# A change to a kernel

A Trainium2 kernel in raw Bass. Each change is traced through the code before it is run; then its result is given, and at the end why.

## The inputs

From the reference program:

~~~python
D_MODEL = 1024
BATCH = 1
SEQ = 512
DEPTH = 1
N_HEADS = 8
HEAD_DIM = 64
V_DIM = 2 * HEAD_DIM
QK_WIDTH = N_HEADS * 2 * HEAD_DIM
ATTN_WIDTH = N_HEADS * V_DIM
Q_BLOCK = 128
SSM_WIDTH = D_MODEL // 2
SSM_GROUP = 16
SSM_GROUPS = SSM_WIDTH // SSM_GROUP
SSM_STATE = 64
DT_MIN = 1e-3
DT_MAX = 1e-1
D_FF = 4 * D_MODEL
N_BUCKETS = 32
MAX_DISTANCE = 128
EPS = 1e-6
IN_WIDTH = 2 * QK_WIDTH + ATTN_WIDTH + SSM_WIDTH + 2 * D_MODEL
SPLITS = [QK_WIDTH, 2 * QK_WIDTH, 2 * QK_WIDTH + ATTN_WIDTH,
          2 * QK_WIDTH + ATTN_WIDTH + SSM_WIDTH,
          2 * QK_WIDTH + ATTN_WIDTH + SSM_WIDTH + D_MODEL]
kernel_name = 'hybrid_diffattn_s5_gated_block'
~~~

The reference program's inputs, by name, type and shape:

~~~text
x: float32 [1, 512, 1024]
g_mix: float32 [1, 1024]
w_in: float32 [1, 1024, 5632]
lambda_q1: float32 [1, 64]
lambda_k1: float32 [1, 64]
lambda_q2: float32 [1, 64]
lambda_k2: float32 [1, 64]
subln_g: float32 [1, 128]
rel_bias: float32 [32, 8]
ssm_a_re: float32 [1, 32, 64]
ssm_a_im: float32 [1, 32, 64]
ssm_log_dt: float32 [1, 32]
ssm_b_re: float32 [1, 32, 64, 16]
ssm_b_im: float32 [1, 32, 64, 16]
ssm_c_re: float32 [1, 32, 16, 64]
ssm_c_im: float32 [1, 32, 16, 64]
ssm_d: float32 [1, 512]
w_glu: float32 [1, 512, 2048]
w_out: float32 [1, 1024, 1024]
g_mlp: float32 [1, 1024]
w1: float32 [1, 1024, 4096]
w2: float32 [1, 4096, 1024]
g_final: float32 [1024]
~~~

## The kernel

This version passes the check below. Parts that the changes do not touch are left out, as marked.

~~~python
import math
from contextlib import ExitStack
import numpy as np
import concourse.bass as bass
from concourse import mybir
from concourse.alu_op_type import AluOpType as ALU
ACT = mybir.ActivationFunctionType
F32 = mybir.dt.float32
F32R = mybir.dt.float32r
P = 128
SEQ, D_MODEL = 512, 1024
N_HEADS, HEAD_DIM, V_DIM = 8, 64, 128
SSM_WIDTH, SSM_GROUP, SSM_GROUPS, SSM_STATE = 512, 16, 32, 64
D_FF = 4096
N_BUCKETS, MAX_DISTANCE = 32, 128
EPS = 1e-6
LAM_INIT = 0.8 - 0.6 * math.exp(-0.3 * 0)
MASKED = -1e30
TOK = SEQ // P
KT = D_MODEL // P
UT = SSM_WIDTH // P
PAIRS = SSM_GROUPS // 2
HALF = SEQ // 2
BIAS_W = 640
BLOCKS = N_HEADS * TOK
RING = 4
U_SSM, U_V, U_GA, U_QK, U_GS, U_GLU, U_OUT, U_MLP = 0, 4, 12, 20, 36, 44, 52, 60
N_UNITS = U_MLP + 64
COL_Q, COL_K, COL_V, COL_U, COL_GA, COL_GS = 0, 1024, 2048, 3072, 3584, 4608
B_SCORE, B_WT, B_O, B_QK, B_Y, B_BU, B_T = 0, 2, 3, 4, 5, 6, 4
def bucket_onehot():
    rel = SEQ - 1 - np.arange(BIAS_W)
    n = np.maximum(rel, 0)
    exact = N_BUCKETS // 2
    large = exact + (np.log(np.maximum(n, 1).astype(np.float32) / np.float32(exact)).astype(np.float32)
                     / np.float32(math.log(MAX_DISTANCE / exact)) * np.float32(N_BUCKETS - exact)).astype(np.int32)
    bucket = np.where(n < exact, n, np.minimum(large, N_BUCKETS - 1))
    return ((bucket[None, :] == np.arange(N_BUCKETS)[:, None]) & (rel >= 0)[None, :]).astype(np.float32)
def build(nc, x, g_mix, w_in, lambda_q1, lambda_k1, lambda_q2, lambda_k2, subln_g, rel_bias,
# ... lines 40 to 43 left out
    at = {"next": base}
    def sb(name, shape, dt=F32, offset=None):
        size = 4 * int(np.prod(shape[1:]))
        if offset is None:
            offset = at["next"]
            at["next"] += (size + 31) // 32 * 32
        at[name] = offset
        return nc.alloc_sbuf_tensor_at(name, list(shape), dt, offset=offset)
    def sem(name):
        return ctx.enter_context(nc.semaphore(name))
    ident = sb("ident", [P, P])
# ... lines 55 to 59 left out
    mixA = sb("mixA", [P, TOK, D_MODEL])
    V = sb("V", [P, TOK, D_MODEL])
    uT = sb("uT", [P, UT, SEQ])
    E_re = sb("E_re", [P, PAIRS, HALF])
    BT = sb("BT", [P, 2, 2, UT, P])
    CT = sb("CT", [P, PAIRS, 2, 2, 32])
# ... lines 66 to 77 left out
    cols = sb("cols", [P, 2 * KT + UT])
# ... lines 79 to 82 left out
    rstd = sb("rstd", [P, 3, TOK])
# ... lines 84 to 93 left out
    assert at["next"] <= nc.sbuf_usable_end, (at["next"], nc.sbuf_usable_end)
    pt = at["qT"]
    prm = sb("prm", [PAIRS, 20, P], offset=pt)
    b_nat = sb("b_nat", [P, 2, PAIRS, SSM_GROUP], offset=pt + 10240)
    c_nat = sb("c_nat", [P, 2, UT, 2, SSM_STATE], offset=pt + 12288)
    c_pk = sb("c_pk", [P, 2, PAIRS, SSM_GROUP], offset=pt + 16384)
    oneh = sb("oneh", [N_BUCKETS, BIAS_W], offset=pt + 18432)
    frow = sb("frow", [N_HEADS, BIAS_W], offset=pt + 20992)
    lamv = sb("lamv", [P, 2, 2, HEAD_DIM], offset=at["rt"] + 11264)
    cols_nat = sb("cols_nat", [2 * KT + UT, P], offset=pt + 23552)
    bb = sb("bb", [P, 2, PAIRS, 32], offset=at["rt"])
    bt = sb("bt", [P, 4, PAIRS, SSM_GROUP], offset=at["rt"] + 4096)
    rb = sb("rb", [N_BUCKETS, N_HEADS], offset=at["rt"] + 8192)
    dtt = sb("dtt", [PAIRS, 2, 2], offset=at["rt"] + 8256)
    em = sb("em", [P, 2, PAIRS, HALF // 2], offset=at["mixA"])
    scaled_ident = sb("scaled_ident", [P, TOK, P], offset=at["V"] + 8192)
    mixS = sb("mixS", [P, TOK, D_MODEL], offset=at["V"])
    gT_hi = sb("gT_hi", [P, UT, SEQ], F32R, offset=at["qT"])
    gT_lo = sb("gT_lo", [P, UT, SEQ], F32R, offset=at["bias"])
    zt = sb("zt", [P, 2, SEQ], offset=at["Pm"] + 4096)
    junk = sb("junk", [P, D_MODEL], offset=at["wT"])
    x2 = sb("x2", [P, TOK, D_MODEL], offset=at["E_im"])
    fT_hi = sb("fT_hi", [P, 2, KT, SEQ], F32R, offset=at["mixA"])
    fT_lo = sb("fT_lo", [P, 2, KT, SEQ], F32R, offset=at["mixA"] + 32768)
    fr = sb("fr", [P, 2, SEQ], offset=at["rt"])
    fs = sb("fs", [P, 2, SEQ], offset=at["rt"] + 4096)
    xg = sb("xg", [P, TOK, 512], offset=at["rt"])
    gfin = sb("gfin", [P, D_MODEL], offset=at["st"])
    assert at["fT_lo"] + 32768 <= at["E_im"]
    ps = ctx.enter_context(nc.psum_tensor("ps", [P, 8, 512], F32))
    g1_col, g2_col, d_col = cols[:, 0:KT], cols[:, KT:2 * KT], cols[:, 2 * KT:2 * KT + UT]
    frow_dram = nc.dram_tensor("frow_dram", [N_HEADS, P, BIAS_W], F32, kind="Internal").ap()
    x_in = [sem(f"x_in{t}") for t in range(TOK)]; cols_in = sem("cols_in"); x_again = sem("x_again"); out_stored = sem("out_stored")
    consts_in = sem("consts_in"); prm_in = sem("prm_in"); gfin_in = sem("gfin_in")
    frow_out = sem("frow_out"); frow_done = sem("frow_done"); frow_mm = sem("frow_mm")
    bias_in = [sem(f"bias_in{i}") for i in range(2)]
    raw_in = [sem(f"raw_in{i}") for i in range(RING)]
    w_hi_done = sem("w_hi_done"); w_lo_done = sem("w_lo_done"); unit_used = sem("unit_used")
    ident_set = sem("ident_set"); tiles_set = sem("tiles_set")
    x_squared = [sem(f"x_squared{t}") for t in range(TOK)]; x_sq = sem("x_sq"); ms_sum = sem("ms_sum"); scale_ready = sem("scale_ready"); x_rt = sem("x_rt"); x_rstd = sem("x_rstd"); scale_set = sem("scale_set")
    turned = sem("turned"); hT_hi_done = sem("hT_hi_done"); hT_lo_done = sem("hT_lo_done")
    u_copied = sem("u_copied")
    nat_ready = sem("nat_ready"); nat_copied = sem("nat_copied"); nat_added = sem("nat_added")
    gates_done = sem("gates_done"); zt_used = sem("zt_used")
    cols_turned = sem("cols_turned"); cols_copied = sem("cols_copied")
    prep = sem("prep"); lam_dots = sem("lam_dots"); args_ready = sem("args_ready"); prm_ready = sem("prm_ready"); prm_copied = sem("prm_copied"); prep_act = sem("prep_act"); prm_turned = sem("prm_turned")
    table = sem("table"); bb_ready = sem("bb_ready"); bb_turned = sem("bb_turned")
    BT_ready = sem("BT_ready"); c_turned = sem("c_turned"); c_packed = sem("c_packed")
    bu_ready = sem("bu_ready"); bu_read = sem("bu_read"); ssm_step = sem("ssm_step"); states_done = sem("states_done")
    y_ready = sem("y_ready"); y_done = sem("y_done"); gelu_done = sem("gelu_done")
    gT_hi_done = sem("gT_hi_done"); gT_lo_done = sem("gT_lo_done")
    qk_copied = sem("qk_copied")
    score_ready = sem("score_ready"); score_read = sem("score_read"); nmax_ready = sem("nmax_ready")
    exp_done = sem("exp_done"); att_step = sem("att_step"); wT_ready = sem("wT_ready")
    wT_copied = sem("wT_copied"); pv_done = sem("pv_done"); o_squared = sem("o_squared")
    o_gated = sem("o_gated"); rsub_step = sem("rsub_step"); mixed_done = sem("mixed_done")
    f_relu = sem("f_relu"); f_hi_done = sem("f_hi_done")
    f_sq = sem("f_sq"); f_lo_done = sem("f_lo_done"); out_ready = sem("out_ready"); gained = sem("gained")
    NAT_OUT, NAT_END = 2 * TOK, 12 * TOK
    block = ctx.enter_context(nc.Block())
    def col_unit(w, c0):
        return w[:, c0:c0 + P].rearrange("(k p) n -> p k n", p=P)
    def row_unit(w, r0, c0):
        return w[r0:r0 + 2 * P, c0:c0 + 512].rearrange("(k p) n -> p k n", p=P)
    def unit_source(u):
        if u < U_V:
            return col_unit(w_in, COL_U + P * u)
        if u < U_GA:
            return row_unit(w_in, 256 * ((u - U_V) % 4), COL_V + 512 * ((u - U_V) // 4))
        if u < U_QK:
            return row_unit(w_in, 256 * ((u - U_GA) % 4), COL_GA + 512 * ((u - U_GA) // 4))
        if u < U_GS:
            return col_unit(w_in, ((u - U_QK) % 2) * COL_K + P * ((u - U_QK) // 2))
# ... lines 167 to 178 left out
    MLP_ORDER = [("up", 0), ("up", 1), ("down", 0), ("up", 2), ("down", 1), ("up", 3), ("down", 2), ("down", 3)]
# ... lines 180 to 192 left out
    def gate_bank(c, t):
        return B_QK if c == 4 else t
    def turn_bank(g, k):
        return (B_T + k) % 8 if g == 0 else B_T + k % 4
    def wait_rows(eng, c, t):
        if t < TOK - 1:
            eng.wait_ge(nat_ready, (TOK - 1) * c + t + 1)
        else:
            eng.wait_ge(unit_used, last_unit(c) + 1)
    FIRST_D = 4
    def slot_parts(n):
        total = 3 * (PAIRS - FIRST_D)
        return [(FIRST_D + p // 3, p % 3) for p in range(total * n // BLOCKS, total * (n + 1) // BLOCKS)]
    def slot_units(n):
        h, i = n // TOK, n % TOK
        if i % 2 == 0 and h < N_HEADS - 1:
            return [U_QK + 2 * (h + 1) + i // 2 + 2]
        return {BLOCKS - 5: [U_GS + 2], BLOCKS - 1: [U_GS + 4, U_GS + 5]}.get(n, [])
    @block.sync
    def _(sp):
        for t in range(TOK):
            sp.dma_start(mixA[:, t, :], x[0, P * t:P * t + P, :]).then_inc(x_in[t], 16)
        def load_raw(u):
            if u >= RING:
                sp.wait_ge(w_lo_done, u - RING + 1)
            dst = raw[:, u % RING, :]
            src = unit_source(u)
            sp.dma_start(dst.rearrange("p (k n) -> p k n", k=src.shape[1]), src).then_inc(raw_in[u % RING], 16)
        def load_bias(h):
            if h >= 2:
                sp.wait_ge(score_read, 2 * TOK * (h - 1))
            else:
                sp.wait_ge(BT_ready, 4)
                sp.wait_ge(c_packed, 4)
                sp.wait_ge(table, 1)
                sp.wait_ge(frow_done, 16)
            src = bass.AP(frow_dram.tensor, h * P * BIAS_W + P - 1, [[BIAS_W - 1, P], [1, SEQ]])
            sp.dma_start(bias[:, h % 2, :], src).then_inc(bias_in[h % 2], 16)
        for u in range(RING):
            load_raw(u)
        for src, dst in ((ssm_log_dt[0].rearrange("(i two) -> i two", two=2), dtt[:, 0, :]),
                         (ssm_a_re[0].rearrange("(i two) s -> i (two s)", two=2), prm[:, 0, :]),
                         (ssm_a_im[0].rearrange("(i two) s -> i (two s)", two=2), prm[:, 1, :])):
            sp.dma_start(dst, src).then_inc(prm_in, 16)
        for src, dst in ((bass.AP(subln_g.tensor, 0, [[0, P], [1, V_DIM]]), gsub[:, :]),
                         (bass.AP(lambda_q1.tensor, 0, [[0, P], [1, HEAD_DIM]]), lamv[:, 0, 0, :]),
                         (bass.AP(lambda_k1.tensor, 0, [[0, P], [1, HEAD_DIM]]), lamv[:, 0, 1, :]),
                         (bass.AP(lambda_q2.tensor, 0, [[0, P], [1, HEAD_DIM]]), lamv[:, 1, 0, :]),
                         (bass.AP(lambda_k2.tensor, 0, [[0, P], [1, HEAD_DIM]]), lamv[:, 1, 1, :]),
                         (rel_bias, rb[:, :]), (onehot, oneh[:, :]),
                         (ssm_b_re[0].rearrange("(i two) s h -> (two s) i h", two=2), b_nat[:, 0, :, :]),
                         (ssm_b_im[0].rearrange("(i two) s h -> (two s) i h", two=2), b_nat[:, 1, :, :]),
                         (ssm_c_re[0].rearrange("(t g) h s -> (g h) t s", g=8), c_nat[:, 0, :, 0, :]),
                         (ssm_c_re[0].rearrange("(t g) h s -> (g h) t s", g=8), c_nat[:, 0, :, 1, :]),
                         (ssm_c_im[0].rearrange("(t g) h s -> (g h) t s", g=8), c_nat[:, 1, :, 0, :]),
                         (ssm_c_im[0].rearrange("(t g) h s -> (g h) t s", g=8), c_nat[:, 1, :, 1, :])):
            sp.dma_start(dst, src).then_inc(consts_in, 16)
        for u in range(RING, N_UNITS):
            load_raw(u)
            if u == U_GA + 4:
                load_bias(0)
                load_bias(1)
            if U_QK + 6 <= u < U_QK + 6 + 2 * (N_HEADS - 2) and u % 2 == 0:
                load_bias((u - U_QK - 6) // 2 + 2)
            if u == U_OUT:
                sp.wait_ge(y_done, UT)
                for t in range(TOK):
                    sp.dma_start(x2[:, t, :], x[0, P * t:P * t + P, :]).then_inc(x_again, 16)
                sp.dma_start(gfin[:, :], bass.AP(g_final.tensor, 0, [[0, P], [1, D_MODEL]])).then_inc(gfin_in, 16)
        for t in range(TOK):
            sp.wait_ge(out_ready, 2 * t + 2)
            sp.dma_start(out[0, P * t:P * t + P, :], x2[:, t, :]).then_inc(out_stored, 16)
        sp.wait_ge(out_stored, 16 * TOK)
    N_PRM, N_CONST, N_COLS = 3, 13, 3
    STEPS = 12
    def add_states(i, eng, add):
        eng.wait_ge(ssm_step, STEPS * i + 11)
        add(st[:, 0, :], rt[:, 0, :], rt[:, 2, :], ALU.subtract).then_inc(states_done, 1)
        eng.wait_ge(ssm_step, STEPS * i + 12)
        add(st[:, 1, :], st[:, 1, :], rt[:, 3, :], ALU.add).then_inc(states_done, 1)
    @block.gpsimd
    def _(pool):
        nc.gpsimd.memset(ident[:, :], 0.0).then_inc(ident_set, 1)
        nc.gpsimd.memset(eps_t[:, :], EPS).then_inc(tiles_set, 1)
        nc.gpsimd.memset(halfpi[:, :], math.pi / 2).then_inc(tiles_set, 1)
        pool.wait_ge(ident_set, 1)
        nc.gpsimd.affine_select(out=ident[:, :], in_=ident[:, :], compare_op=ALU.not_equal, fill=1.0,
                                base=0, pattern=[[-1, P]], channel_multiplier=1).then_inc(ident_set, 1)
        nc.gpsimd.memset(bb[:, :, :, :], 0.0).then_inc(tiles_set, 1)
        nc.gpsimd.memset(CT[:, :, :, :, :], 0.0).then_inc(tiles_set, 1)
        nc.gpsimd.memset(E_re[:, :, 0:1], 1.0).then_inc(tiles_set, 1)
        nc.gpsimd.memset(E_im[:, :, 0:1], 0.0).then_inc(tiles_set, 1)
        def split_lo(u):
            pool.wait_ge(w_hi_done, u + 1)
            nc.gpsimd.tensor_tensor(w_lo[:, u % RING, :], raw[:, u % RING, :],
                                    w_hi[:, u % RING, :].bitcast(F32), ALU.subtract).then_inc(w_lo_done, 1)
        for u in range(U_QK + 4):
            split_lo(u)
        for n in range(BLOCKS):
            for u in slot_units(n):
                split_lo(u)
            for i, part in slot_parts(n):
                if part == 2 and i < PAIRS - 1:
                    add_states(i, pool, nc.gpsimd.tensor_tensor)
            if n == BLOCKS - 5:
                split_lo(U_GS + 3)
        for u in range(U_GS + 6, N_UNITS):
            split_lo(u)
    @block.scalar
    def _(act):
        def col(src):
            return src.rearrange("(k p) -> k p", p=P)
        for src, dst in ((col(g_mix[0]), cols_nat[0:KT, :]), (col(g_mlp[0]), cols_nat[KT:2 * KT, :]),
                         (col(ssm_d[0]), cols_nat[2 * KT:, :])):
            act.dma_start(dst, src).then_inc(cols_in, 16)
        act.wait_ge(tiles_set, 2)
        nc.scalar.activation(osq[:, 0:1], eps_t[:, :], ACT.Sqrt)
        for t in range(TOK):
            if t % 2 == 0:
                act.wait_ge(x_in[t], 16)
                nc.scalar.activation(V[:, 0, :], mixA[:, t, :], ACT.Square,
                                     accum_out=ms[:, 0, 0, t:t + 1]).then_inc(x_squared[t], 1)
            act.wait_ge(x_squared[t], 1)
            nc.scalar.activation(ms[:, 0, 1, t:t + 1], ms[:, 0, 0, t:t + 1], ACT.Sqrt, bias=eps_t[:, :],
                                 scale=1.0 / D_MODEL).then_inc(x_rt, 1)
        def split_hi(u):
            if u >= N_UNITS:
                return
            act.wait_ge(raw_in[u % RING], 16 * (u // RING + 1))
            if u >= RING:
                act.wait_ge(unit_used, u - RING + 1)
            nc.scalar.activation(w_hi[:, u % RING, :], raw[:, u % RING, :], ACT.Identity).then_inc(w_hi_done, 1)
        def turn_hi(g, k, gain):
            act.wait_ge(turned, KT * g + k + 1)
            kw = {} if gain is None else {"scale": gain[:, k:k + 1]}
            nc.scalar.activation(hT_hi[:, k, :], ps[:, turn_bank(g, k), :], ACT.Identity, **kw).then_inc(hT_hi_done, 1)
        act.wait_ge(cols_turned, 1)
        nc.scalar.activation(cols[:, :], ps[:, 0, 0:2 * KT + UT], ACT.Identity).then_inc(cols_copied, 1)
        split_hi(0)
        act.wait_ge(cols_copied, 1)
        for k in range(KT):
            turn_hi(0, k, g1_col)
            if k == 2:
                split_hi(1)
        for u in range(U_SSM, U_V):
            split_hi(u + 2)
            if u == 0:
                act.wait_ge(prm_in, 16 * N_PRM)
                nc.scalar.activation(dtt[:, 1, :], dtt[:, 0, :], ACT.Exp).then_inc(prep_act, 1)
                act.wait_ge(args_ready, 1)
                nc.scalar.activation(prm[:, 4, :], prm[:, 2, :], ACT.Exp).then_inc(prep_act, 1)
                act.wait_ge(lam_dots, 2)
                nc.scalar.activation(nlam[:, 2:4], nlam[:, 0:2], ACT.Exp).then_inc(prep_act, 1)
            if u == 1:
                act.wait_ge(args_ready, 3)
                nc.scalar.activation(prm[:, 6, :], prm[:, 8, :], ACT.Sin).then_inc(prep_act, 1)
                nc.scalar.activation(prm[:, 5, :], prm[:, 9, :], ACT.Sin, bias=halfpi[0:PAIRS, :],
                                     scale=-1.0).then_inc(prep_act, 1)
            act.wait_ge(unit_used, U_SSM + u + 1)
            nc.scalar.activation(uT[:, u, :], ps[:, 4 + u, :], ACT.Identity).then_inc(u_copied, 1)
        act.wait_ge(frow_out, 2)
        act.dma_start(frow_dram, frow[:, :].unsqueeze(1).to_broadcast([N_HEADS, P, BIAS_W])).then_inc(frow_done, 16)
        def copy_c():
            for ri in range(2):
                act.wait_ge(c_turned, ri + 1)
                for g2 in range(2):
                    rows = slice(64 * g2, 64 * g2 + 64)
                    src = ps[rows, 4 + ri, :].rearrange("p (t j g h) -> p (t j) g h", t=UT, g=2, h=SSM_GROUP)
                    nc.scalar.activation(c_pk[rows, ri, :, :], src[:, :, g2, :], ACT.Identity).then_inc(c_packed, 1)
        def copy_bb(half):
            for n in (2 * half, 2 * half + 1):
                act.wait_ge(bb_turned, n + 1)
                nc.scalar.activation(BT[:, n // 2, n % 2, :, :].rearrange("p t s -> p (t s)"),
                                     ps[:, 6 + n % 2, :], ACT.Identity).then_inc(BT_ready, 1)
        for u in range(U_V, U_QK):
            split_hi(u + 2)
# ... lines 369 to 374 left out
            if last:
                for t in range(TOK):
                    wait_rows(act, c, t)
                    if c < 2:
                        nc.scalar.activation(V[:, t, 512 * c:512 * c + 512], ps[:, t, :],
                                             ACT.Identity).then_inc(nat_copied, 1)
                    else:
                        if c == 2:
                            act.wait_ge(table, 1)
                        nc.scalar.activation(mixA[:, t, 512 * (c - 2):512 * (c - 1)], ps[:, t, :], ACT.Tanh,
                                             scale=0.5).then_inc(nat_copied, 1)
        def copy_qk(v):
            act.wait_ge(unit_used, U_QK + v + 1)
            h = v // 2
            if h >= 2:
                act.wait_ge(score_ready, TOK * (h - 1))
            if v == 0:
                act.wait_ge(table, 1)
                act.wait_ge(frow_done, 16)
            dst = (qT, kT)[v % 2][:, h % 2, :]
            nc.scalar.activation(dst, ps[:, B_QK, :], ACT.Identity,
                                 scale=(HEAD_DIM ** -0.5 if v % 2 == 0 else 1.0)).then_inc(qk_copied, 1)
        def exps(n):
            L = P * (n % TOK + 1)
            act.wait_ge(nmax_ready, n + 1)
            for m in range(2):
                nc.scalar.activation(Pm[:, n % 2, m, 0:L], Pm[:, n % 2, m, 0:L], ACT.Exp,
                                     bias=nmx[:, n % 2, m:m + 1],
                                     accum_out=sums[:, n % 2, m:m + 1]).then_inc(exp_done, 1)
        def copy_wT(n):
            L = P * (n % TOK + 1)
            act.wait_ge(wT_ready, n + 1)
            if n >= 2:
                act.wait_ge(pv_done, n - 1)
            nc.scalar.activation(wT[:, n % 2, 0:L], ps[:, B_WT, 0:L], ACT.Identity).then_inc(wT_copied, 1)
        def square_o(h):
            act.wait_ge(pv_done, TOK * (h + 1))
            for i in range(TOK):
                n = TOK * h + i
                if n >= 1:
                    act.wait_ge(o_squared, n)
                nc.scalar.activation(osq[:, :], ps[:, B_O, P * i:P * i + P], ACT.Square,
                                     scale=rinv[:, n % 8, 0:1],
                                     accum_out=ssq[:, i, h:h + 1]).then_inc(o_squared, 1)
        def gate_tanh(c, t):
            wait_rows(act, c, t)
            nc.scalar.activation(mixS[:, t, 512 * (c - 4):512 * (c - 3)], ps[:, gate_bank(c, t), :], ACT.Tanh,
                                 scale=0.5).then_inc(nat_copied, 1)
        for v in range(2):
            split_hi(U_QK + v + 2)
# ... lines 425 to 442 left out
        nc.scalar.activation(ssq[:, :, :], ssq[:, :, :], ACT.Sqrt, bias=eps_t[:, :],
                             scale=1.0 / V_DIM).then_inc(rsub_step, 1)
        for u in range(U_GS + 4, U_GLU):
            split_hi(u + 2)
            if u == U_GS + 4:
# ... lines 448 to 450 left out
                for k in range(UT):
                    act.wait_ge(gelu_done, k + 1)
                    nc.scalar.activation(gT_hi[:, k, :], uT[:, k, :], ACT.Identity).then_inc(gT_hi_done, 1)
        for t in range(TOK):
            gate_tanh(5, t)
        for u in range(U_GLU, U_OUT):
# ... lines 457 to 461 left out
            if (u - U_GLU) % 4 == 1:
                for t in range(TOK):
                    n = TOK * ((c - 6) // 2) + t
                    wait_rows(act, c, t)
                    if n >= 2:
                        act.wait_ge(zt_used, n - 1)
                    nc.scalar.activation(zt[:, n % 2, :], ps[:, t, :], ACT.Tanh, scale=0.5).then_inc(nat_copied, 1)
        for u in range(U_OUT, U_MLP):
            split_hi(u + 2)
# ... lines 471 to 478 left out
        def half_stats(g, half, t, count, before):
            act.wait_ge(nat_added, count)
            if before:
                act.wait_ge(x_sq, before)
            nc.scalar.activation(junk[:, 0:512], x2[:, t, 512 * half:512 * half + 512], ACT.Square,
                                 accum_out=ms[:, g, half, t:t + 1]).then_inc(x_sq, 1)
        f = 0
        for step, (kind, quarter) in enumerate(MLP_ORDER):
            for n in range(8):
                u = U_MLP + 8 * step + n
                split_hi(u + 2)
                if kind == "up":
                    act.wait_ge(unit_used, u + 1)
                    if f >= 2:
                        act.wait_ge(f_sq, f - 1)
                        act.wait_ge(f_hi_done, f - 1)
                    nc.scalar.activation(fr[:, f % 2, :], ps[:, B_T + f % 4, :], ACT.Relu).then_inc(f_relu, 1)
# ... lines 496 to 498 left out
                    nc.scalar.activation(fT_hi[:, quarter % 2, n, :], fr[:, f % 2, :],
                                         ACT.Square).then_inc(f_hi_done, 1)
                    f += 1
                    if quarter == 0 and n >= 4:
# ... lines 503 to 505 left out
                        if t == 3:
                            act.wait_ge(x_sq, 2 * TOK)
                            act.wait_ge(ms_sum, 1)
                            nc.scalar.activation(ms[:, 1, 1, :], ms[:, 1, 1, :], ACT.Identity, bias=eps_t[:, :],
                                                 scale=1.0 / D_MODEL).then_inc(x_rt, 1)
        for t in range(TOK):
            half_stats(2, 0, t, NAT_END - TOK, 2 * TOK + t)
        act.wait_ge(x_sq, 3 * TOK)
        nc.scalar.activation(ms[:, 2, 0, :], ms[:, 2, 0, :], ACT.Identity, bias=eps_t[:, :],
                             scale=1.0 / D_MODEL).then_inc(x_rt, 1)
        nc.scalar.activation(osq[:, 0:1], eps_t[:, :], ACT.Sqrt)
        def scale_out(t):
            act.wait_ge(x_rstd, TOK + t + 1)
            act.wait_ge(gained, t + 1)
            nc.scalar.activation(x2[:, t, 0:512], x2[:, t, 0:512], ACT.Identity,
                                 scale=rstd[:, 2, t:t + 1]).then_inc(out_ready, 1)
        for t in range(TOK):
            half_stats(2, 1, t, NAT_END - TOK + t + 1, 3 * TOK + t)
            if t:
                scale_out(t - 1)
            act.wait_ge(x_sq, 3 * TOK + t + 1)
            act.wait_ge(x_rt, TOK + 2)
            nc.scalar.activation(ms[:, 2, 1, t:t + 1], ms[:, 2, 1, t:t + 1], ACT.Sqrt,
                                 bias=ms[:, 2, 0, t:t + 1], scale=1.0 / D_MODEL).then_inc(x_rt, 1)
        scale_out(TOK - 1)
    @block.vector
    def _(dve):
        steps = [0]
        def link(ins):
            steps[0] += 1
            ins.then_inc(prep, 1)
        def settle():
            dve.wait_ge(prep, steps[0])
        TT, TS, STT = nc.vector.tensor_tensor, nc.vector.tensor_scalar, nc.vector.scalar_tensor_tensor
        def turn_lo(g, k, gain):
            dve.wait_ge(hT_hi_done, KT * g + k + 1)
            src, hi = ps[:, turn_bank(g, k), :], hT_hi[:, k, :].bitcast(F32)
            if gain is None:
                ins = TT(hT_lo[:, k, :], src, hi, ALU.subtract)
            else:
                ins = STT(out=hT_lo[:, k, :], in0=src, scalar=gain[:, k:k + 1], in1=hi,
                          op0=ALU.mult, op1=ALU.subtract)
            ins.then_inc(hT_lo_done, 1)
        for t in range(1, TOK, 2):
            dve.wait_ge(x_in[t], 16)
            if t > 1:
                dve.wait_ge(x_squared[t - 2], 1)
            nc.vector.tensor_tensor_reduce(out=V[:, 1, :], in0=mixA[:, t, :], in1=mixA[:, t, :], scale=1.0,
                                           scalar=0.0, op0=ALU.mult, op1=ALU.add,
                                           accum_out=ms[:, 0, 0, t:t + 1]).then_inc(x_squared[t], 1)
        dve.wait_ge(ident_set, 2)
        for t in range(TOK):
            dve.wait_ge(x_rt, t + 1)
            nc.vector.reciprocal(rstd[:, 0, t:t + 1], ms[:, 0, 1, t:t + 1]).then_inc(x_rstd, 1)
            dve.wait_ge(x_rstd, t + 1)
            TS(scaled_ident[:, t, :], ident[:, :], rstd[:, 0, t:t + 1], None, ALU.mult).then_inc(scale_set, 1)
        dve.wait_ge(cols_copied, 1)
        for k in range(KT):
            turn_lo(0, k, g1_col)
        def prow(i):
            return prm[:, i, :]
        A_RE, A_IM, A_DT, TH, MAG, COS, SIN, TURNS, RED, ABS, LR, LI, DEN, T0, T1, CR, CI = range(17)
        dt_b = dtt[:, 1, :].unsqueeze(2).to_broadcast([PAIRS, 2, SSM_STATE])
        def by_group(i):
            return prow(i).rearrange("i (two s) -> i two s", two=2)
        dve.wait_ge(prep_act, 1)
        TT(by_group(A_DT), by_group(A_RE), dt_b, ALU.mult).then_inc(args_ready, 1)
        link(TT(by_group(TH), by_group(A_IM), dt_b, ALU.mult))
        settle()
        dve.wait_ge(consts_in, 16 * N_CONST)
        for j in range(2):
# ... lines 577 to 582 left out
        BIG = 1.5 * 2.0 ** 23
# ... lines 584 to 595 left out
        settle()
        TS(prow(RED), prow(RED), 3.1415925, -3.1415925, ALU.min, ALU.max).then_inc(args_ready, 1)
        dve.wait_ge(args_ready, 2)
        STT(out=prow(ABS), in0=prow(RED), scalar=-1.0, in1=prow(RED), op0=ALU.mult,
# ... lines 600 to 626 left out
        dve.wait_ge(prm_turned, 1)
        nc.vector.tensor_copy(mag[:, :, :].rearrange("p a i -> p (a i)"), ps[:, 4, 0:5 * PAIRS]).then_inc(prm_copied, 1)
        dve.wait_ge(prm_copied, 1)
        dve.wait_ge(frow_mm, 1)
        TS(frow[:, 0:512], ps[0:N_HEADS, 5, :], 1.0, None, ALU.mult).then_inc(frow_out, 1)
        TS(frow[:, 512:BIAS_W], ps[0:N_HEADS, 6, 0:BIAS_W - 512], 0.0, MASKED, ALU.mult, ALU.add).then_inc(frow_out, 1)
        link(TT(nlam[:, 0:1], nlam[:, 3:4], nlam[:, 2:3], ALU.subtract))
        settle()
# ... lines 635 to 656 left out
        dve.wait_ge(tiles_set, 6)
        dve.wait_ge(turned, KT)
        levels = HALF.bit_length() - 1
        for lv in range(levels):
# ... lines 661 to 710 left out
        def halves(ap):
            return ap.rearrange("p (c j) -> p c j", c=2)
        def ssm_part(i, part):
            def done(k):
                dve.wait_ge(ssm_step, STEPS * i + k)
            er = E_re[:, i:i + 1, :].to_broadcast([P, 2, HALF])
# ... lines 717 to 748 left out
        def y_skip(ut):
            dve.wait_ge(y_ready, 4 * ut + 4)
            STT(out=uT[:, ut, :], in0=uT[:, ut, :], scalar=d_col[:, ut:ut + 1], in1=ps[:, B_Y, :],
                op0=ALU.mult, op1=ALU.add).then_inc(y_done, 1)
        def gate_a(c):
            for t in range(TOK):
                dve.wait_ge(nat_copied, TOK * (2 + c) + t + 1)
                g = mixA[:, t, 512 * c:512 * c + 512].rearrange("p (h v) -> p h v", v=V_DIM)
                STT(out=g, in0=g, scalar=1.0, in1=gsub[:, :].unsqueeze(1).to_broadcast([P, 4, V_DIM]),
                    op0=ALU.add, op1=ALU.mult).then_inc(gates_done, 1)
# ... lines 759 to 764 left out
        def pre(n):
            h, i = n // TOK, n % TOK
            L = P * (i + 1)
# ... lines 768 to 776 left out
            dve.wait_ge(score_read, 2 * n + 2)
            TS(nmx[:, n % 2, :], mx[:, n % 2, :], -1.0, None, ALU.mult).then_inc(nmax_ready, 1)
        def post(n):
            L = P * (n % TOK + 1)
            dve.wait_ge(exp_done, 2 * n + 2)
            nc.vector.reciprocal(rinv[:, n % 8, :], sums[:, n % 2, :]).then_inc(att_step, 1)
            dve.wait_ge(att_step, 3 * n + 1)
            STT(out=cfac[:, n % 2, :], in0=rinv[:, n % 8, 1:2], scalar=sums[:, n % 2, 0:1], in1=nlam[:, 0:1],
                op0=ALU.mult, op1=ALU.mult).then_inc(att_step, 1)
            dve.wait_ge(att_step, 3 * n + 2)
            STT(out=Pm[:, n % 2, 0, 0:L], in0=Pm[:, n % 2, 1, 0:L], scalar=cfac[:, n % 2, :],
                in1=Pm[:, n % 2, 0, 0:L], op0=ALU.mult, op1=ALU.add).then_inc(att_step, 1)
        def gate_o(h):
            dve.wait_ge(o_squared, TOK * (h + 1))
            for i in range(TOK):
                n = TOK * h + i
                g = mixA[:, i, V_DIM * h:V_DIM * h + V_DIM]
                STT(out=g, in0=ps[:, B_O, P * i:P * i + P], scalar=rinv[:, n % 8, 0:1], in1=g,
                    op0=ALU.mult, op1=ALU.mult).then_inc(o_gated, 1)
# ... lines 796 to 809 left out
        def gate_s(c):
            for t in range(TOK):
                dve.wait_ge(nat_copied, TOK * (4 + c) + t + 1)
                g = mixS[:, t, 512 * c:512 * c + 512]
                TS(g, g, 0.25, 0.25, ALU.mult, ALU.add).then_inc(gates_done, 1)
        y_skip(UT - 1)
        gate_s(0)
# ... lines 817 to 820 left out
        for half in range(2):
# ... lines 822 to 831 left out
            else:
                dve.wait_ge(rsub_step, 1)
                nc.vector.reciprocal(rsub[:, :, :], ssq[:, :, :]).then_inc(rsub_step, 1)
            for t in range(TOK):
                wait_rows(dve, (7 + 2 * half), t)
                dve.wait_ge(zt_used, TOK * half + t + 1)
                TT(mixS[:, t, cols], ps[:, t, :], mixS[:, t, cols], ALU.mult).then_inc(nat_added, 1)
            dve.wait_ge(rsub_step, 2)
            dve.wait_ge(o_gated, BLOCKS)
            for t in range(TOK):
                dve.wait_ge(nat_added, TOK * half + t + 1)
                for h in range(4 * half, 4 * half + 4):
                    hc = slice(V_DIM * h, V_DIM * h + V_DIM)
# ... lines 845 to 849 left out
        def add_chunk(c, index):
            for t in range(TOK):
                add_rows(c, index, t)
        def add_rows(c, index, t):
            wait_rows(dve, c, t)
            if index > 3:
                dve.wait_ge(nat_added, TOK * (index - 2) + t + 1)
            cols = slice(512 * (c % 2), 512 * (c % 2) + 512)
            if c < 12:
                ins = TT(x2[:, t, cols], x2[:, t, cols], ps[:, t, :], ALU.add)
            else:
                ins = STT(out=x2[:, t, cols], in0=ps[:, t, :], scalar=rstd2[:, t:t + 1], in1=x2[:, t, cols],
                          op0=ALU.mult, op1=ALU.add)
            ins.then_inc(nat_added, 1)
        add_chunk(10, 2)
        for k in range(0, 4):
# ... lines 866 to 870 left out
        for kind, quarter in MLP_ORDER:
            if kind == "up":
                for n in range(8):
                    dve.wait_ge(f_relu, f + 1)
                    if f >= 2:
                        dve.wait_ge(f_lo_done, f - 1)
                    TT(fs[:, f % 2, :], fr[:, f % 2, :], fr[:, f % 2, :], ALU.mult).then_inc(f_sq, 1)
                    dve.wait_ge(f_sq, f + 1)
                    dve.wait_ge(f_hi_done, f + 1)
                    TT(fT_lo[:, quarter % 2, n, :], fs[:, f % 2, :], fT_hi[:, quarter % 2, n, :].bitcast(F32),
                       ALU.subtract).then_inc(f_lo_done, 1)
                    f += 1
                if quarter == 0:
                    dve.wait_ge(x_sq, 2 * TOK)
                    TT(ms[:, 1, 1, :], ms[:, 1, 0, :], ms[:, 1, 1, :], ALU.add).then_inc(ms_sum, 1)
                    dve.wait_ge(x_rt, TOK + 1)
                    nc.vector.reciprocal(rstd2[:, :], ms[:, 1, 1, :]).then_inc(scale_ready, 1)
                    dve.wait_ge(scale_ready, 1)
            else:
                for half in range(2):
                    if (quarter, half) != (3, 1):
                        add_chunk(12 + 2 * quarter + half, 4 + 2 * quarter + half)
        dve.wait_ge(gfin_in, 16)
        dve.wait_ge(x_sq, 3 * TOK)
        for t in range(TOK):
            dve.wait_ge(nat_added, NAT_END - TOK)
            TT(x2[:, t, 0:512], x2[:, t, 0:512], gfin[:, 0:512], ALU.mult).then_inc(gained, 1)
        def norm_out(t):
            dve.wait_ge(x_rt, TOK + 2 + t + 1)
            nc.vector.reciprocal(rstd[:, 2, t:t + 1], ms[:, 2, 1, t:t + 1]).then_inc(x_rstd, 1)
            dve.wait_ge(x_rstd, TOK + t + 1)
            dve.wait_ge(gained, TOK + t + 1)
            TS(x2[:, t, 512:1024], xg[:, t, :], rstd[:, 2, t:t + 1], None, ALU.mult).then_inc(out_ready, 1)
        for t in range(TOK):
            add_rows(19, 11, t)
            dve.wait_ge(nat_added, NAT_END - TOK + t + 1)
            TT(xg[:, t, :], x2[:, t, 512:1024], gfin[:, 512:1024], ALU.mult).then_inc(gained, 1)
            if t:
                norm_out(t - 1)
        norm_out(TOK - 1)
    @block.tensor
    def _(pe):
        def mm3(dst, a_hi, a_lo, b_hi, b_lo, start, stop):
            nc.tensor.matmul(dst, a_hi, b_hi, start=start, stop=False)
            nc.tensor.matmul(dst, a_hi, b_lo, start=False, stop=False)
            return nc.tensor.matmul(dst, a_lo, b_hi, start=False, stop=stop)
        mlp_first = U_MLP
        def col_mm(u, bank, ks):
            for k in ks:
                if u == U_SSM:
                    pe.wait_ge(hT_lo_done, k + 1)
                elif u == mlp_first:
                    pe.wait_ge(hT_lo_done, 2 * KT + k + 1)
                c = slice(P * k, P * k + P)
                mm = mm3(ps[:, bank, :], w_hi[:, u % RING, c], w_lo[:, u % RING, c],
                         hT_hi[:, k, :], hT_lo[:, k, :], k == 0, k == KT - 1)
            return mm
# ... lines 928 to 943 left out
        def unit_done(mm):
            mm.then_inc(unit_used, 1)
        COPIED = {0: 0, 1: 1, 2: 2, 3: 3, 4: 4, 5: 5, 6: 6, 8: 7}
        ADDED = {7: 0, 9: 1}
        ADDED.update({c: c - 8 for c in range(10, 20)})
        def nat_free(c, t):
            if c == 0:
                pe.wait_ge(hT_lo_done, KT)
            elif c == 4:
                if t == 0:
# ... lines 954 to 965 left out
            else:
                pe.wait_ge(nat_added, TOK * ADDED[c - 1] + t + 1)
        def turn(g, ks, src, ready, count):
            pe.wait_ge(ready, count)
            for k in ks:
                if k >= 4:
                    pe.wait_ge(hT_lo_done, KT * g + k - 3)
                elif g == 1:
                    pe.wait_ge(qk_copied, 2 * N_HEADS)
                    pe.wait_ge(nat_copied, 5 * TOK)
                    pe.wait_ge(y_done, UT)
                elif g == 2:
                    pe.wait_ge(hT_lo_done, 2 * KT)
                for t in range(TOK):
                    mm = nc.tensor.transpose(ps[:, turn_bank(g, k), P * t:P * t + P], src[:, t, P * k:P * k + P],
                                             ident[:, :])
                mm.then_inc(turned, 1)
        def drive(i):
            j, ut = i % 4, i // 4
            rows = slice(32 * j, 32 * j + 32)
            pe.wait_ge(BT_ready, 4)
            pe.wait_ge(u_copied, ut + 1)
            if i:
                pe.wait_ge(ssm_step, STEPS * (i - 1) + 4)
            for c in range(2):
                for ri in range(2):
                    mm = nc.tensor.matmul(ps[:, B_BU + ri, HALF * c:HALF * c + HALF], BT[rows, c, ri, ut, :],
                                          uT[rows, ut, HALF * c:HALF * c + HALF], start=True, stop=True)
            mm.then_inc(bu_ready, 1)
        def readout(i):
            j, ut = i % 4, i // 4
            pe.wait_ge(states_done, 2 * i + 2)
            if j == 0 and ut:
                pe.wait_ge(y_done, ut)
            if i == 0:
                pe.wait_ge(table, 1)
            for c in range(2):
                for ri in range(2):
                    mm = nc.tensor.matmul(ps[32 * j:32 * j + 32, B_Y, HALF * c:HALF * c + HALF],
                                          CT[:, i, c, ri, :], st[:, ri, HALF * c:HALF * c + HALF],
                                          start=(ri == 0), stop=(ri == 1), tile_position=(0, 32 * j))
            mm.then_inc(y_ready, 1)
        pe.wait_ge(ident_set, 2)
        pe.wait_ge(cols_in, 16 * N_COLS)
        nc.tensor.transpose(ps[:, 0, 0:2 * KT + UT], cols_nat[:, :],
                            ident[0:2 * KT + UT, 0:2 * KT + UT]).then_inc(cols_turned, 1)
        for t in range(TOK):
            pe.wait_ge(scale_set, t + 1)
            for k in range(KT):
                if t == 0 and k == 4:
                    pe.wait_ge(cols_copied, 1)
                mm = nc.tensor.matmul(ps[:, turn_bank(0, k), P * t:P * t + P], mixA[:, t, P * k:P * k + P],
                                      scaled_ident[:, t, :], start=True, stop=True)
                if t == TOK - 1:
                    mm.then_inc(turned, 1)
        for u in range(U_SSM, U_V):
            pe.wait_ge(w_lo_done, u + 1)
            unit_done(col_mm(u, 4 + u, range(KT)))
        pe.wait_ge(prm_ready, 1)
        pe.wait_ge(u_copied, 1)
        for n, row in enumerate((4, 5, 6, 15, 16)):
            mm = nc.tensor.transpose(ps[:, 4, PAIRS * n:PAIRS * n + PAIRS], prm[:, row, :],
                                     ident[0:PAIRS, 0:PAIRS])
        mm.then_inc(prm_turned, 1)
        pe.wait_ge(consts_in, 16 * N_CONST)
        pe.wait_ge(u_copied, 3)
        nc.tensor.matmul(ps[0:N_HEADS, 5, :], rb[:, :], oneh[:, 0:512], start=True, stop=True)
        nc.tensor.matmul(ps[0:N_HEADS, 6, 0:BIAS_W - 512], rb[:, :], oneh[:, 512:BIAS_W], start=True,
                         stop=True).then_inc(frow_mm, 1)
        def turn_c():
            for ri in range(2):
                pe.wait_ge((prm_copied, frow_out)[ri], ri + 1)
                for ut in range(UT):
                    mm = nc.tensor.transpose(ps[:, 4 + ri, P * ut:P * ut + P],
                                             c_nat[:, ri, ut, :, :].rearrange("p a s -> p (a s)"), ident[:, :])
                mm.then_inc(c_turned, 1)
        def turn_bb(half):
            for ri in range(2):
# ... lines 1044 to 1046 left out
                else:
                    pe.wait_ge(frow_out, 2)
                    pe.wait_ge(u_copied, UT)
                for ut in range(UT):
                    mm = nc.tensor.transpose(ps[:, 6 + ri, P * ut:P * ut + P],
# ... lines 1052 to 1070 left out
        def qk_part(v, part):
            u = U_QK + v
            if part == 0:
                pe.wait_ge(w_lo_done, u + 1)
                if v:
                    pe.wait_ge(qk_copied, v)
                else:
                    pe.wait_ge(c_packed, 4)
            mm = col_mm(u, B_QK, range(4 * part, 4 * part + 4))
            if part:
                unit_done(mm)
# ... lines 1082 to 1084 left out
        def scores(n):
            h, i = n // TOK, n % TOK
            L = P * (i + 1)
# ... lines 1088 to 1097 left out
        def turn_w(n):
            pe.wait_ge(att_step, 3 * n + 3)
            if n:
                pe.wait_ge(wT_copied, n)
            for j in range(n % TOK + 1):
                mm = nc.tensor.transpose(ps[:, B_WT, P * j:P * j + P], Pm[:, n % 2, 0, P * j:P * j + P],
                                         ident[:, :])
            mm.then_inc(wT_ready, 1)
        def pv(n):
            h, i = n // TOK, n % TOK
            pe.wait_ge(wT_copied, n + 1)
            if i == 0 and h:
                pe.wait_ge(o_gated, TOK * h)
            for j in range(i + 1):
                mm = nc.tensor.matmul(ps[:, B_O, P * i:P * i + P], wT[:, n % 2, P * j:P * j + P],
                                      V[:, j, V_DIM * h:V_DIM * h + V_DIM], start=(j == 0), stop=(j == i))
            mm.then_inc(pv_done, 1)
# ... lines 1115 to 1128 left out
        def fill_ssm(n):
            for i, part in slot_parts(n):
                if part == 0 and i + 1 < PAIRS:
                    drive(i + 1)
                if part == 2:
                    readout(i)
# ... lines 1135 to 1167 left out
        for step, (kind, quarter) in enumerate(MLP_ORDER):
            for n in range(8):
                u = U_MLP + 8 * step + n
                if kind == "up":
                    pe.wait_ge(w_lo_done, u + 1)
                    if f < 4:
                        pe.wait_ge(hT_lo_done, 2 * KT + 4 + f + 1)
                    else:
                        pe.wait_ge(f_relu, f - 3)
# ... lines 1177 to 1183 left out
_INS = ['x', 'g_mix', 'w_in', 'lambda_q1', 'lambda_k1', 'lambda_q2', 'lambda_k2', 'subln_g', 'rel_bias',
        'ssm_a_re', 'ssm_a_im', 'ssm_log_dt', 'ssm_b_re', 'ssm_b_im', 'ssm_c_re', 'ssm_c_im', 'ssm_d',
        'w_glu', 'w_out', 'g_mlp', 'w1', 'w2', 'g_final']
def kernel(**inputs):
# ... lines 1188 to 1193 left out
    for name, a in given.items():
        arrays[f"in_{name}"] = a
        ap = nc.dram_tensor(f"in_{name}", a.shape, mybir.dt.from_np(a.dtype), kind="ExternalInput").ap()
        args.append(ap[0] if name in ("w_in", "w_glu", "w_out", "w1", "w2") else ap)
    out = nc.dram_tensor("out", (1, SEQ, D_MODEL), F32, kind="ExternalOutput").ap()
# ... lines 1199 to 1202 left out
~~~

## The check

Each version is built for the chip and then run in the instruction-level simulator with its race detector on. The run must end, and the outputs must be finite and agree with the reference within bounds. A version can fail by a data race, a semaphore race, a deadlock, NaN or inf, wrong values, a read of memory that it has not written, or a refusal by the build. The simulator fills memory that was never written with NaN and refuses most reads of bytes that still belong to an earlier tile.

## Change 1, to the kernel above

~~~diff
--- before.py
+++ after.py
@@ -106,7 +106,6 @@
     rb = sb("rb", [N_BUCKETS, N_HEADS], offset=at["rt"] + 8192)
     dtt = sb("dtt", [PAIRS, 2, 2], offset=at["rt"] + 8256)
     em = sb("em", [P, 2, PAIRS, HALF // 2], offset=at["mixA"])
-    scaled_ident = sb("scaled_ident", [P, TOK, P], offset=at["V"] + 8192)
     mixS = sb("mixS", [P, TOK, D_MODEL], offset=at["V"])
     gT_hi = sb("gT_hi", [P, UT, SEQ], F32R, offset=at["qT"])
     gT_lo = sb("gT_lo", [P, UT, SEQ], F32R, offset=at["bias"])
@@ -130,7 +129,7 @@
     raw_in = [sem(f"raw_in{i}") for i in range(RING)]
     w_hi_done = sem("w_hi_done"); w_lo_done = sem("w_lo_done"); unit_used = sem("unit_used")
     ident_set = sem("ident_set"); tiles_set = sem("tiles_set")
-    x_squared = [sem(f"x_squared{t}") for t in range(TOK)]; x_sq = sem("x_sq"); ms_sum = sem("ms_sum"); scale_ready = sem("scale_ready"); x_rt = sem("x_rt"); x_rstd = sem("x_rstd"); scale_set = sem("scale_set")
+    x_squared = [sem(f"x_squared{t}") for t in range(TOK)]; x_sq = sem("x_sq"); ms_sum = sem("ms_sum"); scale_ready = sem("scale_ready"); x_rt = sem("x_rt"); x_rstd = sem("x_rstd"); x_scaled = sem("x_scaled")
     turned = sem("turned"); hT_hi_done = sem("hT_hi_done"); hT_lo_done = sem("hT_lo_done")
     u_copied = sem("u_copied")
     nat_ready = sem("nat_ready"); nat_copied = sem("nat_copied"); nat_added = sem("nat_added")
@@ -148,7 +147,7 @@
     wT_copied = sem("wT_copied"); pv_done = sem("pv_done"); o_squared = sem("o_squared")
     o_gated = sem("o_gated"); rsub_step = sem("rsub_step"); mixed_done = sem("mixed_done")
     f_relu = sem("f_relu"); f_hi_done = sem("f_hi_done")
-    f_sq = sem("f_sq"); f_lo_done = sem("f_lo_done"); out_ready = sem("out_ready"); gained = sem("gained")
+    f_sq = sem("f_sq"); f_lo_done = sem("f_lo_done"); out_ready = sem("out_ready"); gained = sem("gained"); rows_gained = sem("rows_gained"); out_ready_hi = sem("out_ready_hi")
     NAT_OUT, NAT_END = 2 * TOK, 12 * TOK
     block = ctx.enter_context(nc.Block())
     def col_unit(w, c0):
@@ -260,7 +259,8 @@
                     sp.dma_start(x2[:, t, :], x[0, P * t:P * t + P, :]).then_inc(x_again, 16)
                 sp.dma_start(gfin[:, :], bass.AP(g_final.tensor, 0, [[0, P], [1, D_MODEL]])).then_inc(gfin_in, 16)
         for t in range(TOK):
-            sp.wait_ge(out_ready, 2 * t + 2)
+            sp.wait_ge(out_ready, t + 1)
+            sp.wait_ge(out_ready_hi, t + 1)
             sp.dma_start(out[0, P * t:P * t + P, :], x2[:, t, :]).then_inc(out_stored, 16)
         sp.wait_ge(out_stored, 16 * TOK)
     N_PRM, N_CONST, N_COLS = 3, 13, 3
@@ -270,6 +270,9 @@
         add(st[:, 0, :], rt[:, 0, :], rt[:, 2, :], ALU.subtract).then_inc(states_done, 1)
         eng.wait_ge(ssm_step, STEPS * i + 12)
         add(st[:, 1, :], st[:, 1, :], rt[:, 3, :], ALU.add).then_inc(states_done, 1)
+    def gain_rows(eng, mult, t):
+        eng.wait_ge(nat_added, NAT_END - TOK + t + 1)
+        mult(xg[:, t, :], x2[:, t, 512:1024], gfin[:, 512:1024], ALU.mult).then_inc(rows_gained, 1)
     @block.gpsimd
     def _(pool):
         nc.gpsimd.memset(ident[:, :], 0.0).then_inc(ident_set, 1)
@@ -298,6 +301,9 @@
                 split_lo(U_GS + 3)
         for u in range(U_GS + 6, N_UNITS):
             split_lo(u)
+        pool.wait_ge(gfin_in, 16)
+        for t in range(TOK - 1):
+            gain_rows(pool, nc.gpsimd.tensor_tensor, t)
     @block.scalar
     def _(act):
         def col(src):
@@ -310,8 +316,11 @@
         for t in range(TOK):
             if t % 2 == 0:
                 act.wait_ge(x_in[t], 16)
-                nc.scalar.activation(V[:, 0, :], mixA[:, t, :], ACT.Square,
+                nc.scalar.activation(V[:, t, :], mixA[:, t, :], ACT.Square,
                                      accum_out=ms[:, 0, 0, t:t + 1]).then_inc(x_squared[t], 1)
+            if t == 2:
+                act.wait_ge(cols_turned, 1)
+                nc.scalar.activation(cols[:, :], ps[:, 0, 0:2 * KT + UT], ACT.Identity).then_inc(cols_copied, 1)
             act.wait_ge(x_squared[t], 1)
             nc.scalar.activation(ms[:, 0, 1, t:t + 1], ms[:, 0, 0, t:t + 1], ACT.Sqrt, bias=eps_t[:, :],
                                  scale=1.0 / D_MODEL).then_inc(x_rt, 1)
@@ -326,8 +335,6 @@
             act.wait_ge(turned, KT * g + k + 1)
             kw = {} if gain is None else {"scale": gain[:, k:k + 1]}
             nc.scalar.activation(hT_hi[:, k, :], ps[:, turn_bank(g, k), :], ACT.Identity, **kw).then_inc(hT_hi_done, 1)
-        act.wait_ge(cols_turned, 1)
-        nc.scalar.activation(cols[:, :], ps[:, 0, 0:2 * KT + UT], ACT.Identity).then_inc(cols_copied, 1)
         split_hi(0)
         act.wait_ge(cols_copied, 1)
         for k in range(KT):
@@ -546,19 +553,22 @@
                 ins = STT(out=hT_lo[:, k, :], in0=src, scalar=gain[:, k:k + 1], in1=hi,
                           op0=ALU.mult, op1=ALU.subtract)
             ins.then_inc(hT_lo_done, 1)
-        for t in range(1, TOK, 2):
+        def x_square(t):
             dve.wait_ge(x_in[t], 16)
-            if t > 1:
-                dve.wait_ge(x_squared[t - 2], 1)
-            nc.vector.tensor_tensor_reduce(out=V[:, 1, :], in0=mixA[:, t, :], in1=mixA[:, t, :], scale=1.0,
+            nc.vector.tensor_tensor_reduce(out=V[:, t, :], in0=mixA[:, t, :], in1=mixA[:, t, :], scale=1.0,
                                            scalar=0.0, op0=ALU.mult, op1=ALU.add,
                                            accum_out=ms[:, 0, 0, t:t + 1]).then_inc(x_squared[t], 1)
-        dve.wait_ge(ident_set, 2)
-        for t in range(TOK):
+        def x_scale(t):
             dve.wait_ge(x_rt, t + 1)
             nc.vector.reciprocal(rstd[:, 0, t:t + 1], ms[:, 0, 1, t:t + 1]).then_inc(x_rstd, 1)
             dve.wait_ge(x_rstd, t + 1)
-            TS(scaled_ident[:, t, :], ident[:, :], rstd[:, 0, t:t + 1], None, ALU.mult).then_inc(scale_set, 1)
+            TS(mixA[:, t, :], mixA[:, t, :], rstd[:, 0, t:t + 1], None, ALU.mult).then_inc(x_scaled, 1)
+        x_square(1)
+        x_scale(0)
+        x_scale(1)
+        x_square(3)
+        x_scale(2)
+        x_scale(3)
         dve.wait_ge(cols_copied, 1)
         for k in range(KT):
             turn_lo(0, k, g1_col)
@@ -899,12 +909,12 @@
             dve.wait_ge(x_rt, TOK + 2 + t + 1)
             nc.vector.reciprocal(rstd[:, 2, t:t + 1], ms[:, 2, 1, t:t + 1]).then_inc(x_rstd, 1)
             dve.wait_ge(x_rstd, TOK + t + 1)
-            dve.wait_ge(gained, TOK + t + 1)
-            TS(x2[:, t, 512:1024], xg[:, t, :], rstd[:, 2, t:t + 1], None, ALU.mult).then_inc(out_ready, 1)
+            dve.wait_ge(rows_gained, t + 1)
+            TS(x2[:, t, 512:1024], xg[:, t, :], rstd[:, 2, t:t + 1], None, ALU.mult).then_inc(out_ready_hi, 1)
         for t in range(TOK):
             add_rows(19, 11, t)
-            dve.wait_ge(nat_added, NAT_END - TOK + t + 1)
-            TT(xg[:, t, :], x2[:, t, 512:1024], gfin[:, 512:1024], ALU.mult).then_inc(gained, 1)
+            if t == TOK - 1:
+                gain_rows(dve, TT, t)
             if t:
                 norm_out(t - 1)
         norm_out(TOK - 1)
@@ -1010,12 +1020,12 @@
         nc.tensor.transpose(ps[:, 0, 0:2 * KT + UT], cols_nat[:, :],
                             ident[0:2 * KT + UT, 0:2 * KT + UT]).then_inc(cols_turned, 1)
         for t in range(TOK):
-            pe.wait_ge(scale_set, t + 1)
+            pe.wait_ge(x_scaled, t + 1)
             for k in range(KT):
                 if t == 0 and k == 4:
                     pe.wait_ge(cols_copied, 1)
-                mm = nc.tensor.matmul(ps[:, turn_bank(0, k), P * t:P * t + P], mixA[:, t, P * k:P * k + P],
-                                      scaled_ident[:, t, :], start=True, stop=True)
+                mm = nc.tensor.transpose(ps[:, turn_bank(0, k), P * t:P * t + P], mixA[:, t, P * k:P * k + P],
+                                         ident[:, :])
                 if t == TOK - 1:
                     mm.then_inc(turned, 1)
         for u in range(U_SSM, U_V):
~~~

### Trace

1. The hunks, in diff order.
- Buffer `scaled_ident` (in `V` + 8192) is removed.
- Semaphore `scale_set` becomes `x_scaled`; `rows_gained` and `out_ready_hi` are new.
- SP's output stores wait `out_ready >= t + 1` and `out_ready_hi >= t + 1`.
- New helper `gain_rows(eng, mult, t)`: waits on `nat_added`, writes `xg[:, t, :]`, increments `rows_gained`.
- GpSimd ends with `gfin_in`, then `gain_rows` for t = 0, 1, 2.
- ScalarE squares go to `V[:, t, :]`; the `cols` copy moves into trip t == 2.
- VectorE gets `x_square` and `x_scale`; `mixA` is scaled in place; the `ident_set` wait goes.
- VectorE's `norm_out` waits on `rows_gained` and increments `out_ready_hi`; only t = 3 is gained on VectorE.
- TensorE waits `x_scaled` and transposes `mixA[:, t, ...]` against `ident`.

2. Square scratch. Each `V` row is 4096 bytes. ScalarE writes rows 0 and 2, VectorE rows 1 and 3, so dropping the wait on `x_squared[t - 2]` leaves no shared row. ScalarE waits on every `x_squared[t]` before it later fills `V` with `nat_copied` values. With `scaled_ident` gone, rows 2 and 3 have no other tenant at this point. Each `ms[:, 0, 0, t:t + 1]` column has one writer.

3. Does scaling `mixA` in place overtake the squaring? `x_scale(t)` starts with `dve.wait_ge(x_rt, t + 1)`. ScalarE makes that increment after `act.wait_ge(x_squared[t], 1)`, in order of t. For t = 0 the chain is ScalarE square, Sqrt, `x_rt` = 1, scale; for t = 3 it is VectorE square, ScalarE Sqrt, `x_rt` = 4, scale. `rstd[:, 0, t]` is covered by `dve.wait_ge(x_rstd, t + 1)`. The residual uses a fresh load of `x` into `x2`, so the overwritten rows are not needed there. Source and destination patterns are identical, not shifted, so the partial-overlap hazard of the two-port mode is not present.

4. Can the start deadlock? VectorE runs square 1, scale 0, scale 1, square 3, scale 2, scale 3. ScalarE needs `x_squared[1]` for trip 1, available at once. Trip 2 needs `cols_turned`, which TensorE produces before any `x_scaled` wait. TensorE at t = 0, k = 4 waits `cols_copied`, supplied in ScalarE trip 2, which depends only on `x_in[2]` and `cols_turned`. Trip 3 needs square 3, issued after scale 1, whose `x_rt` = 2 is already there. No cycle.

5. Banks and the lost `ident_set` wait. The `cols` transpose fills bank 0; `turn_bank(0, k)` gives banks 4 to 7 for k = 0..3 and 0 to 3 for k = 4..7. The `cols_copied` wait before k = 4 protects bank 0. VectorE still waits `cols_copied`, which follows TensorE's `ident_set >= 2`, so `ident` is ordered for it too. The transpose input, identity and PSUM output are all fp32; the result is x·rstd transposed, as before. `em` overlays `mixA`, but VectorE's `dve.wait_ge(turned, KT)` stands before the table loop.

6. GpSimd's operands in the tail. `xg`, `x2` and `gfin` are SBUF tensors, legal for a GpSimd `tensor_tensor`; the Trainium skill's ban concerns PSUM only. `gfin` is covered by `pool.wait_ge(gfin_in, 16)`. `xg` is 8192 bytes at `rt`, over `fr` and `fs`. Is their last use finished? GpSimd waits `nat_added >= NAT_END - TOK + t + 1` = 45, 46, 47. Those come from `add_rows(19, 11, t)`, later on VectorE than the MLP elementwise work and its waits on `f_relu` and `f_hi_done`; VectorE's queue is strict FIFO. The same increment publishes the `x2` row that GpSimd reads. This closes for the write side.

7. Output stores. `out_ready` is now incremented only by ScalarE's `scale_out`, `out_ready_hi` only by VectorE's `norm_out`, each in order of t, so `t + 1` names row t exactly. `gained` reaches 4 from the loop over the left halves, and `scale_out(t)` waits `gained >= t + 1`. Nothing remaining needs counts above 4.

8. `rows_gained`: does `t + 1` name row t as well? GpSimd increments for rows 0, 1, 2; VectorE increments for row 3 through `gain_rows(dve, TT, t)`. The VectorE loop by hand:
- t = 0: add row 0.
- t = 1: add row 1, then `norm_out(0)` waits `rows_gained >= 1`. Only GpSimd can have incremented.
- t = 2: add row 2, then `norm_out(1)` waits for 2. Only GpSimd again.
- t = 3: add row 3, `gain_rows(dve, TT, 3)` increments, then `norm_out(2)` waits for 3.

9. At that last wait, the value 3 can be GpSimd rows 0, 1, 2, or GpSimd rows 0, 1 plus VectorE row 3. Does another wait hold VectorE's row 3 behind GpSimd's row 2? `gain_rows` on VectorE waits only `nat_added >= 48`, its own increment. `norm_out(1)` proves rows 0 and 1 only. In `norm_out(2)`, `x_rt >= TOK + 5` follows ScalarE's statistics on `x2`, and `x_rstd` is VectorE's own. Neither passes through GpSimd. So the two increments are unordered and the wait for 3 can be met by different sets.

10. The consequence: if the wrong set satisfies it, `TS(x2[:, 2, 512:1024], xg[:, 2, :], ...)` may read `xg` row 2 before GpSimd writes it, and overwrite `x2` row 2 while GpSimd reads it. `norm_out(3)` waits for 4, which needs all four increments, so that one is sound.

11. Weighing. The start of the kernel holds: step 3's `x_rt` chain closes the in-place scaling. The ambiguous `rows_gained >= 3` is present on every schedule as a structure; the data conflict on `xg` and `x2` row 2 is its consequence and depends on the missing order. The forecast is a semaphore race at `norm_out(2)`, with a data race as the alternative report.

Verdict before the run: it fails with a semaphore race (chance of passing: 5 in 100).

### Result

The version failed with a data race.

~~~text
RaceCondition: Single-core race (core 0)
READ(xg_112) without proper synchronization with prior op WRITE(xg_112) which is Pool instruction #162, but this READ is only synchronized with Pool instructions through #161.
Prior Instruction I-733 :  PL TensorTensor wait:S[nat_added]>=47 out=[dt.float32@xg_112_set+1024:[[2048, 128], [1, 512]]] in=[dt.float32@x2_107_set+2560:[[4096, 128], [1, 512]], dt.float32@gfin_113_set+512:[[1024, 128], [1, 512]]] op=AluOpType.mult  update:S[rows_gained]++1
Current Instruction I-3465 : DVE TensorScalarPtr wait:S[rows_gained]>=3 out=[dt.float32@x2_107_set+2560:[[4096, 128], [1, 512]]] in=[dt.float32@xg_112_set+1024:[[2048, 128], [1, 512]], dt.float32@rstd_78_set+10:[[12, 128], [1, 1]]] op0=AluOpType.mult reverse0=False op1=AluOpType.bypass reverse1=False apply_transpose=False is_tensor_scalar_addr=False is_scalar_tensor_tensor=False is_tensor_tensor_scan=False negate_second_output=False  update:S[out_ready_hi]++1
~~~

## Trying a fix

Steps 9 and 10 found this: DVE I-3465 waits `rows_gained` >= 3, while Pool I-733, instruction #162, writes `xg` row 2; the wait proves Pool only through #161. Row 3 on VectorE needs another semaphore; `gained`, fed only by VectorE, supplies count `TOK + 1` without an added stall.

~~~diff
--- before.py
+++ after.py
@@ -271,7 +271,7 @@
         eng.wait_ge(ssm_step, STEPS * i + 12)
         add(st[:, 1, :], st[:, 1, :], rt[:, 3, :], ALU.add).then_inc(states_done, 1)
-    def gain_rows(eng, mult, t):
+    def gain_rows(eng, mult, t, done):
         eng.wait_ge(nat_added, NAT_END - TOK + t + 1)
-        mult(xg[:, t, :], x2[:, t, 512:1024], gfin[:, 512:1024], ALU.mult).then_inc(rows_gained, 1)
+        mult(xg[:, t, :], x2[:, t, 512:1024], gfin[:, 512:1024], ALU.mult).then_inc(done, 1)
     @block.gpsimd
     def _(pool):
@@ -304,5 +304,5 @@
         pool.wait_ge(gfin_in, 16)
         for t in range(TOK - 1):
-            gain_rows(pool, nc.gpsimd.tensor_tensor, t)
+            gain_rows(pool, nc.gpsimd.tensor_tensor, t, rows_gained)
     @block.scalar
     def _(act):
@@ -910,10 +910,13 @@
             nc.vector.reciprocal(rstd[:, 2, t:t + 1], ms[:, 2, 1, t:t + 1]).then_inc(x_rstd, 1)
             dve.wait_ge(x_rstd, TOK + t + 1)
-            dve.wait_ge(rows_gained, t + 1)
+            if t < TOK - 1:
+                dve.wait_ge(rows_gained, t + 1)
+            else:
+                dve.wait_ge(gained, TOK + 1)
             TS(x2[:, t, 512:1024], xg[:, t, :], rstd[:, 2, t:t + 1], None, ALU.mult).then_inc(out_ready_hi, 1)
         for t in range(TOK):
             add_rows(19, 11, t)
             if t == TOK - 1:
-                gain_rows(dve, TT, t)
+                gain_rows(dve, TT, t, gained)
             if t:
                 norm_out(t - 1)
~~~

`rows_gained` now counts only GpSimd rows 0, 1 and 2, so 3 proves row 2. `gained` gets four left halves and then row 3, all from VectorE in order, so 5 proves row 3 and ScalarE's waits up to 4 keep their meaning. The new risk is the fifth increment beside the wait for 4, but the passing kernel already had that pattern. A second fault hidden by the first is the larger doubt. Chance of passing: 90 in 100.

The patched version passed the check.

The run confirms the split: `rows_gained` now counts only GpSimd's rows 0 to 2, and `gained` at `TOK + 1` names row 3. The pass covers the simulator's schedule and race detector; the patched version was not run on a chip. The patch cures the fault and keeps the whole change, with rows 0 to 2 on GpSimd and row 3 on VectorE. In the printed tail `out_ready`, `out_ready_hi`, `gained`, `nat_added`, `x_rt` and `x_rstd` each have one producer, so no other printed place there needs the same mend.

## Why change 1 failed

A count by itself orders a read after a write only if every set of increments reaching it includes the writer's, or one ordered after the write; the code and the message give this rule. In the passing kernel VectorE's in-order queue wrote every `xg` row and made every `gained` increment.

The result on a chip can be wrong when VectorE gets ahead: the Trainium skill's architecture page says engines synchronize only through semaphores. Whether that timing occurs is not run.

The trace in hindsight. Steps 8 to 10 reached the fault, including the row, the count of 3 and the read of `xg`. Step 11 chose the wrong class: it put "a semaphore race at `norm_out(2)`" first and "a data race as the alternative report".

It assumed, without checking, that the ambiguous count would be reported ahead of the access it fails to guard. Step 10 already held the deciding pair, GpSimd's write and VectorE's read of `xg` row 2. With no other order between them, that is by itself an unordered access to the same SBUF bytes.

The listed classes overlap here. For the wait for 3, GpSimd's row 2 increment can be the uncounted one, and it is ordered neither after the wait nor after VectorE's row 3 increment, which may be counted. The message shows only which class this checker raised. Of the deciding counts, 45 to 47 for `nat_added` in step 6 and `TOK + 5` for `x_rt` in step 9 hold. The patch changed only which semaphore row 3 increments and the wait for it.

In step 4, "depends only on `x_in[2]` and `cols_turned`" is too narrow: ScalarE reaches trip 2 only after its wait for `x_squared[1]` in trip 1. VectorE makes that increment before any of its waits on `x_rt`, so no cycle follows from it.

To carry over. When work is split between two engines that increment one semaphore, list the sets of increments that can reach each awaited count; if one set omits the writer of the bytes read next, and nothing else orders that writer, the unordered read and write are a data race, as this checker reported.
